# A change to a kernel

A Trainium2 kernel in raw Bass. Each change is traced through the code before it is run; then its result is given, and at the end why.

## The inputs

From the reference program:

~~~python
D_MODEL = 1024
BATCH = 1
SEQ = 256
DEPTH = 1
N_HEADS = 8
HEAD_DIM = 64
ATTN_WIDTH = N_HEADS * HEAD_DIM
ATTN_SCALE = HEAD_DIM ** -0.5
IDX_HEADS = 8
IDX_DIM = 64
IDX_SCALE = (IDX_HEADS ** -0.5) * (IDX_DIM ** -0.5)
TOPK_MAX = 256
Q_BLOCK = 128
CONV_CH = 512
CONV_WIDTH = 31
N_BRANCH = 2
N_BUCKETS = 32
MAX_DISTANCE = 128
N_EXPERTS = 32
TOP_K_EXPERTS = 4
D_EXPERT = 1024
SWIGLU_LIMIT = 7.0
SWIGLU_ALPHA = 1.702
PLE_DIM = 256
LN_EPS = 1e-5
DEEPNORM_ALPHA = (2 * DEPTH) ** 0.25
DEEPNORM_BETA = (8 * DEPTH) ** -0.25
IN_SPLITS = [ATTN_WIDTH, ATTN_WIDTH, ATTN_WIDTH, IDX_HEADS * IDX_DIM, IDX_DIM, IDX_HEADS,
             2 * CONV_CH, D_MODEL, D_MODEL]
IN_COLS = sum(IN_SPLITS)
kernel_name = "hybrid_dsa_conformer_moe_block"
_drawn_inputs = setup_inputs
def setup_inputs(seed: int = 0) -> dict:
    key = jax.random.key(seed)
    ks = jax.random.split(key, 26)
    f32 = jnp.float32
    def nrm(k, shape, fan_in, scale=1.0):
        return jax.random.normal(k, shape, f32) * (scale * fan_in ** -0.5)
    def small(k, shape, s=0.02):
        return jax.random.normal(k, shape, f32) * s
    L = DEPTH
    return {
        "x": jax.random.normal(ks[0], (BATCH, SEQ, D_MODEL), f32),
        "p": jax.random.normal(ks[1], (DEPTH, BATCH, SEQ, PLE_DIM), f32),
        "w_in": nrm(ks[2], (L, D_MODEL, IN_COLS), D_MODEL),
        "b_in": small(ks[3], (L, IN_COLS)),
        "w_o_attn": nrm(ks[4], (L, ATTN_WIDTH, D_MODEL), ATTN_WIDTH),
        "w_dw": nrm(ks[5], (L, CONV_WIDTH, CONV_CH), CONV_WIDTH),
        "b_dw": small(ks[6], (L, CONV_CH)),
        "conv_ln_g": 1.0 + small(ks[7], (L, CONV_CH)),
        "conv_ln_b": small(ks[8], (L, CONV_CH)),
        "w_o_conv": nrm(ks[9], (L, CONV_CH, D_MODEL), CONV_CH),
        "w_out": nrm(ks[10], (L, D_MODEL, D_MODEL), D_MODEL, DEEPNORM_BETA),
        "ln1_g": 1.0 + small(ks[11], (L, D_MODEL)),
        "ln1_b": small(ks[12], (L, D_MODEL)),
        "w_router": nrm(ks[13], (L, D_MODEL, N_EXPERTS), D_MODEL),
        "b_router": small(ks[14], (L, N_EXPERTS), 0.01),
        "w_gate_up": nrm(ks[15], (L, N_EXPERTS, D_MODEL, 2 * D_EXPERT), D_MODEL),
        "b_gate_up": small(ks[16], (L, N_EXPERTS, 2 * D_EXPERT)),
        "w_down": nrm(ks[17], (L, N_EXPERTS, D_EXPERT, D_MODEL), D_EXPERT, DEEPNORM_BETA),
        "b_down": small(ks[18], (L, N_EXPERTS, D_MODEL)),
        "w_ple_gate": nrm(ks[19], (L, D_MODEL, D_MODEL), D_MODEL),
        "w_ple_proj": nrm(ks[20], (L, PLE_DIM, D_MODEL), PLE_DIM, DEEPNORM_BETA),
        "ln2_g": 1.0 + small(ks[21], (L, D_MODEL)),
        "ln2_b": small(ks[22], (L, D_MODEL)),
        "rel_bias": small(ks[23], (N_BUCKETS, N_HEADS), 0.5),
    }
def setup_inputs(seed=0):
    import zlib
    import numpy as np
    out = dict(_drawn_inputs(seed))
    spreads = {}
    factors = {'b_dw': 3.281,
     'conv_ln_g': 4.217,
     'conv_ln_b': 4.547,
     'b_router': 3.382,
     'b_gate_up': 8.0,
     'b_down': 6.627,
     'ln2_g': 2.748,
     'ln2_b': 2.828}
    for name, (base, spread) in spreads.items():
        noise = np.random.default_rng([zlib.crc32(name.encode()), seed]).standard_normal(out[name].shape)
        drawn = base * np.exp(spread * noise) if base else spread * noise
        out[name] = __import__('jax').numpy.asarray(drawn.astype(out[name].dtype))
    for name, factor in factors.items():
        out[name] = (out[name] * factor).astype(out[name].dtype)
    return out
~~~

## The kernel

This version passes the check below. Parts that the changes do not touch are left out, as marked.

~~~python
import concourse.bass as bass
from concourse import mybir
from contextlib import ExitStack
import math
import numpy as np
D, S, P = 1024, 256, 128
NT = S // P
KD = D // P
H, HD = 8, 64
TOPK = min(256, S // 4)
IDX_SCALE = (8 ** -0.5) * (64 ** -0.5)
CW, CC = 31, 512
NB = 32
NE, TOPE = 32, 4
PD = 256
CAP = 64
LIMIT, SW_ALPHA = 7.0, 1.702
EPS = 1e-5
ALPHA = 2 ** 0.25
NEG = -1.0e30
BELOW = -3.0e38
TAKEN = -3.4e38
Q0, K0, V0, QI0 = 0, 512, 1024, 1536
KI0, WI0, CA0, CG0, GA0, GC0, IN_COLS = 2048, 2112, 2120, 2632, 3144, 4168, 5192
NS = 12
SLOT = 2048
CW256 = 256
FRONT = ([("in", QI0, 256), ("in", QI0 + 256, 256), ("in", KI0, 72)]
# ... lines 29 to 33 left out
NF = len(FRONT)
CPE = 12
NCHUNK = NF + NE * CPE
TILES = ["qi"] * 4 + ["q"] * 4 + ["k"] * 4 + ["a", "a", "g", "g"] * 2 + ["ga"] * 8 + ["gc"] * 8
def rel_bucket_onehot():
    dist = (S - 1) - np.arange(S + P)
    d = np.maximum(dist, 1).astype(np.float32)
    large = 16 + (np.log(d / np.float32(16)) / np.float32(math.log(128 / 16)) * np.float32(16)).astype(np.int32)
    bucket = np.where(dist < 16, dist, np.minimum(large, NB - 1))
    return ((bucket[None, :] == np.arange(NB)[:, None]) & (dist >= 0)[None, :]).astype(np.float32)
BANK_ORDER = (0, 2, 1, 3)
class Tally:
    def __init__(self, start=0):
        self.n = start
    def up(self, k=1):
        self.n += k
        return self.n
def program(nc, x, xT, pT, w_in, bT, bki, b_in, w_oa, w_oc, w_out, dwT, convT, ln1g, ln1b, w_r, b_r,
            w_gu, bguT, w_dn, b_dn, w_pg, w_pp, ln2g, ln2b, relb, onehot, out, table, counts_dram):
    F32, I32, U32 = mybir.dt.float32, mybir.dt.int32, mybir.dt.uint32
    ALU, ACT, AX = mybir.AluOpType, mybir.ActivationFunctionType, mybir.AxisListType
    ctx = ExitStack()
    with ctx:
        def sb(name, shape, dt=F32):
            return ctx.enter_context(nc.sbuf_tensor(name, shape, dt))
        def sem(name):
            return ctx.enter_context(nc.semaphore(name))
        ring = sb("ring", [P, NS, SLOT])
        arena = sb("arena", [P, 27400])
        bank = [ctx.enter_context(nc.psum_tensor(f"bank{i}", [P, 512], F32)) for i in range(8)]
        def view(at, n):
            return arena[:, at:at + n]
# ... lines 66 to 75 left out
        U = CW - 1 + S
# ... lines 77 to 95 left out
        XT = view(o, 1024).rearrange("p (k q c) -> p k q c", k=KD, q=2)
        hsb = view(o + 1024, 2048)
        gt = view(o + 3072, 512).rearrange("p (f c) -> p f c", f=8)
        up = view(o + 3584, 512).rearrange("p (f c) -> p f c", f=8)
        sg = view(o + 4096, 512).rearrange("p (f c) -> p f c", f=8)
        act_sb = view(o + 4608, 512).rearrange("p (f c) -> p f c", f=8)
        ysb = view(o + 5120, 1024)
        G2 = view(o + 6144, 512).rearrange("p (q t) -> p q t", q=2)
        sel = view(o + 6656, 256).rearrange("p (t q c) -> p t q c", t=NT, q=2)
# ... lines 105 to 107 left out
        ident, flip, upper, ones = (view(o + P * j, P) for j in range(4))
        o += 512
        iota_c = view(o, CAP)
        iota_e = view(o + 64, NE)
# ... lines 112 to 126 left out
        NEP = NE + 2
        mask = view(o + 392, NT * NEP).rearrange("p (t e) -> p t e", t=NT)
        gate = view(o + 460, NT * NEP).rearrange("p (t e) -> p t e", t=NT)
        slot1 = view(o + 528, NT * NEP).rearrange("p (t e) -> p t e", t=NT)
        rl = view(o + 596, NT * NE).rearrange("p (t e) -> p t e", t=NT)
        br = view(o + 660, NE)
        bgu = view(o + 692, NE * 16).rearrange("p (e f) -> p e f", e=NE)
        selg = view(o + 1204, 512).rearrange("p (q t h c) -> p q t h c", q=2, t=NT, h=2)
        assert o + 1716 <= 27400
        relb_sb = sb("relb_sb", [NB, H])
        oneh_sb = sb("oneh_sb", [NB, S + P])
        tab_sb = sb("tab_sb", [H, S + P])
        wr_sb = sb("wr_sb", [P, KD, NE])
        idxu = sb("idxu", [P, NT, 8], U32)
        cnt_i = sb("cnt_i", [P, NE], I32)
        bd_sb = view(15736, 1024)[0:NE, :]
        gT_sb = view(16760, 256)[0:NE, :]
        pT_sb = view(17016, 512).rearrange("p (k t) -> p k t", k=2)
        wpp_sb = view(6144, 2048).rearrange("p (k d) -> p k d", k=2)
        vb = view(13688, 512)
        arrived = [sem(f"slot{i}_arrived") for i in range(NS)]
        chunk_used = sem("chunk_used")
        small_in = sem("small_in")
# ... lines 150 to 152 left out
        consts = sem("consts")
        pool_chain = sem("pool_chain")
# ... lines 155 to 174 left out
        var1, std1, x1_ready = sem("var1"), sem("std1"), sem("x1_ready")
        xt_done, x1T_out = sem("x1T_done"), sem("x1T_out")
        rl_done, rl_shift, rl_exp = sem("rl_done"), sem("rl_shift"), sem("rl_exp")
        mask_ready, cum_done, cnt_ready, cnt_out = sem("mask_ready"), sem("cum_done"), sem("cnt_ready"), sem("cnt_out")
        selg_ready, selg_part, sel_ready = sem("selg_ready"), sem("selg_part"), sem("sel_ready")
        gath_done, xt_half, xt_ready = sem("gath_done"), sem("xt_half"), sem("xt_ready")
        gT_done, gT_out, bias_done, acc_out = sem("gT_done"), sem("gT_out"), sem("bias_done"), sem("acc_out")
        sgt_done, g2_out, gu_done, h_out = sem("sgt_done"), sem("g2_out"), sem("gu_done"), sem("h_out")
        comb_done, t_done, t_read = sem("comb_done"), sem("t_done"), sem("t_read")
        sw_biased, sw_summed, sw_prod = sem("sw_biased"), sem("sw_summed"), sem("sw_prod")
        sig_in, sig_out, act_ready = sem("sig_in"), sem("sig_out"), sem("act_ready")
        d_done, y_half, y_sb_out = sem("d_done"), sem("y_half"), sem("y_sb_out")
# ... lines 187 to 189 left out
        def wslot(i):
            return ring[:, i % NS, :]
# ... lines 192 to 213 left out
        def expert_used(e, c):
            if c == KD - 1:
                return gu_done, e * 4 + 4
            if c == CPE - 1:
                return d_done, e + 1
            return chunk_used, e * (CPE - 2) + (c + 1 if c < KD else c)
        def expert_slot(c):
            w = wslot(NF + c)
            return w if c < KD else w.rearrange("p (k d) -> p k d", k=2)
        with nc.Block() as block:
            @block.sync
            def _(sp):
                sp.dma_start(xT_sb, xT.rearrange("(k p) t -> p k t", p=P)).then_inc(xT_in, 16)
                for i, (what, c0, n) in enumerate(FRONT):
                    if i >= NS:
                        sp.wait_ge(*front_used(i - NS))
                    sp.dma_start(w_view(i), src[what][:, c0:c0 + n].rearrange("(k p) c -> p k c", p=P)
                                 ).then_inc(arrived[i % NS], 16)
                for c in range(CPE):
                    i = NF + c
                    sp.wait_ge(*front_used(i - NS))
                    sp.dma_start(expert_slot(c), expert_chunk(0, c)).then_inc(arrived[i % NS], 16)
            @block.gpsimd
            def _(g):
                n = Tally()
                g.memset(ident, 0.0).then_inc(pool_chain, 1)
                g.memset(flip, 0.0).then_inc(pool_chain, 1)
                g.memset(upper, 1.0).then_inc(pool_chain, 1)
                g.memset(u_sb[:, :, 0:CW - 1], 0.0).then_inc(consts, 1)
                g.memset(ones, 1.0).then_inc(consts, 1)
                g.memset(epsc, EPS).then_inc(consts, 1)
                g.memset(mask[:, :, :], 0.0).then_inc(consts, 1)
                g.memset(gate[:, :, :], 0.0).then_inc(consts, 1)
                g.memset(slot1[:, :, :], 0.0).then_inc(consts, 1)
                g.iota(iota_c, [[1, CAP]], base=1, channel_multiplier=0,
                       allow_small_or_imprecise_dtypes=True).then_inc(consts, 1)
                g.iota(iota_e, [[1, NE]], base=0, channel_multiplier=0,
                       allow_small_or_imprecise_dtypes=True).then_inc(consts, 1)
                g.wait_ge(pool_chain, 3)
                g.affine_select(out=ident, in_=ident, compare_op=ALU.not_equal, fill=1.0, base=0,
                                pattern=[[-1, P]], channel_multiplier=1).then_inc(consts, 1)
                g.affine_select(out=flip, in_=flip, compare_op=ALU.not_equal, fill=1.0, base=-(P - 1),
                                pattern=[[1, P]], channel_multiplier=1).then_inc(consts, 1)
                g.affine_select(out=upper, in_=upper, compare_op=ALU.is_gt, fill=0.0, base=0,
                                pattern=[[1, P]], channel_multiplier=-1).then_inc(consts, 1)
                g.wait_ge(relu_used, 2 * H)
                g.affine_select(out=score[:, 0:P], in_=score[:, 0:P], compare_op=ALU.is_ge, fill=BELOW,
                                base=0, pattern=[[-1, P]], channel_multiplier=1).then_inc(score_masked, 1)
                g.affine_select(out=score[:, P:3 * P], in_=score[:, P:3 * P], compare_op=ALU.is_ge, fill=BELOW,
                                base=P, pattern=[[-1, S]], channel_multiplier=1).then_inc(score_masked, 1)
                g.wait_ge(chosen, 1)
                g.affine_select(out=amask[:, 0:P], in_=amask[:, 0:P], compare_op=ALU.is_ge, fill=NEG,
                                base=0, pattern=[[-1, P]], channel_multiplier=1).then_inc(amask_ready, 1)
                g.affine_select(out=amask[:, P:3 * P], in_=amask[:, P:3 * P], compare_op=ALU.is_ge, fill=NEG,
                                base=P, pattern=[[-1, S]], channel_multiplier=1).then_inc(amask_ready, 1)
            @block.tensor
            def _(pe):
# ... lines 271 to 417 left out
                pe.matmul(bank[5][:, 0:NE], upper, mask[:, 0, 0:NE], start=True, stop=True)
                pe.matmul(bank[5][:, NE:2 * NE], upper, mask[:, 1, 0:NE], start=True, stop=False)
                pe.matmul(bank[5][:, NE:2 * NE], ones, mask[:, 0, 0:NE], start=False, stop=True)
                pe.matmul(bank[5][:, 2 * NE:3 * NE], ones, mask[:, 0, 0:NE], start=True, stop=False)
                pe.matmul(bank[5][:, 2 * NE:3 * NE], ones, mask[:, 1, 0:NE], start=False, stop=True).then_inc(cum_done, 1)
            @block.scalar
            def _(a):
                a.dma_start(relb_sb[:, :], relb).then_inc(relb_in, 16)
                a.dma_start(oneh_sb[:, :], onehot).then_inc(relb_in, 16)
                a.dma_start(bT_sb, bT).then_inc(small_in, 16)
                a.dma_start(bki_sb, bki).then_inc(small_in, 16)
                a.dma_start(bwi, b_in[WI0:WI0 + 8].partition_broadcast(P)).then_inc(small_in, 16)
                a.dma_start(vb, b_in[V0:V0 + 512].partition_broadcast(P)).then_inc(small_in, 16)
                a.dma_start(dw, dwT.rearrange("p (a j) -> p a j", a=4)).then_inc(small_in, 16)
                a.dma_start(cv, convT.rearrange("p (j a) -> p j a", j=3)).then_inc(small_in, 16)
                a.dma_start(wr_sb[:, :, :], w_r.rearrange("(k p) e -> p k e", p=P)).then_inc(small_in, 16)
# ... lines 434 to 440 left out
                a.wait_ge(tab_out, 16)
                skew = bass.AP(tensor=table.tensor, offset=0, ap=[[1, P], [S + P, H], [1, S]])
                a.dma_start(hankel, skew).then_inc(hankel_in, 16)
                a.wait_ge(small_in, 16 * 9)
                cnt = Tally()
                def evac(dst, func, bias, scale=1.0):
                    n = cnt.n
                    a.wait_ge(tile_done, n + 1)
                    a.activation(dst, bank[n % 4][:, 0:S], func, bias=bias, scale=scale).then_inc(tile_out, 1)
                    cnt.up()
# ... lines 451 to 496 left out
                a.wait_ge(centred, 1)
                a.activation(cg, cy, ACT.Square).then_inc(sq_ready, 1)
                a.wait_ge(var_done, 1)
                a.wait_ge(consts, 11)
                a.activation(relu[:, 0, 0:S], bank[5][:, 0:S], ACT.Sqrt, bias=epsc, scale=1.0 / CC).then_inc(std_ready, 1)
                a.wait_ge(norm_ready, 4)
                a.activation(cg, cy, ACT.Sigmoid).then_inc(csig_ready, 1)
                a.wait_ge(merged_ready, 8)
                a.dma_start(pT_sb, pT.rearrange("(k p) t -> p k t", p=P)).then_inc(ple_in, 16)
# ... lines 506 to 521 left out
                            i.then_inc(a_chain, 1)
                a.wait_ge(rl_shift, 2)
                a.activation(rl[:, :, :], rl[:, :, :], ACT.Exp).then_inc(rl_exp, 1)
                a.wait_ge(cnt_ready, 1)
                a.dma_start(counts_dram, cnt_i[0:1, :]).then_inc(cnt_out, 16)
                a.wait_ge(cnt_out, 16)
            @block.vector
            def _(v):
                c = Tally()
                v.wait_ge(small_in, 16 * 9)
                nc.vector.tensor_scalar(bq, bT_sb[:, 4:8], 0.125, None, ALU.mult).then_inc(bq_ready, 1)
                v.wait_ge(wi_done, 2)
                nc.vector.tensor_tensor(wsc, bank[7][:, 0:16].rearrange("p (t h) -> p t h", t=NT),
# ... lines 535 to 574 left out
                for t, (lo, n) in enumerate(((0, P), (P, S))):
                    nc.vector.tensor_reduce(mx[:, t, :], logit[:, :, lo:lo + n], AX.X, ALU.max).then_inc(v_chain, 1)
                    v.wait_ge(v_chain, c.up())
                    nc.vector.tensor_scalar(mx[:, t, :], mx[:, t, :], -1.0, None, ALU.mult).then_inc(max_ready, 1)
                v.wait_ge(consts, 11)
                for a in range(2):
                    v.wait_ge(tile_out, 16 + 4 * a)
                    nc.vector.tensor_tensor(u_sb[:, 2 * a:2 * a + 2, CW - 1:U], cy[:, 2 * a:2 * a + 2, :],
# ... lines 583 to 691 left out
                for t in range(NT):
                    nc.vector.scalar_tensor_tensor(slot1[:, t, 0:NE], bank[5][:, t * NE:(t + 1) * NE], 1.0,
                                                   mask[:, t, 0:NE], ALU.add, ALU.mult).then_inc(v_chain, 1)
                    c.up()
                nc.vector.tensor_copy(cnt_i[:, :], bank[5][:, 2 * NE:3 * NE]).then_inc(cnt_ready, 1)
        def gather(pe, experts):
            for k in range(KD):
                for t in range(NT):
                    mm = pe.matmul(bank[4 + k // 4][:, (k % 4) * P:(k % 4 + 1) * P], x1[:, t, k * P:(k + 1) * P],
                                   sel[:, t, :, :], start=(t == 0), stop=(t == NT - 1))
            return mm
        def gate_up(pe, w, k, q, done=None):
            a = (k % 2) * CAP
            for n in BANK_ORDER:
                mm = pe.matmul(bank[n][a:a + CAP, :], XT[:, k, q, :], w[:, n * 512:(n + 1) * 512],
                               start=(k < 2), stop=(k >= KD - 2))
                if k == KD - 1:
                    mm.then_inc(done, 1)
            return mm
        def turn(pe, hh):
            for g in range(2):
                for f in range(4):
                    at = g * 1024 + (4 * hh + f) * P
                    mm = pe.transpose(bank[4 + 2 * hh + g][:, f * P:(f + 1) * P], hsb[:, at:at + P], ident)
            return mm
        def down(pe, w, f, kk):
            a = (f % 2) * CAP
            for n in range(2):
                mm = pe.matmul(bank[6 + n][a:a + CAP, :], act_sb[:, f, :], w[:, kk * 1024 + n * 512:kk * 1024 + (n + 1) * 512],
                               start=(f < 2), stop=(f >= 6))
            return mm
        def combine(pe, q, j):
            return pe.matmul(bank[4 + j % 2][:, :], G2[:, q, (j // 2) * P:(j // 2 + 1) * P],
                             ysb[:, (j % 2) * 512:(j % 2) * 512 + 512], start=True, stop=True)
        def acc_part(j):
            return acc[:, j // 2, (j % 2) * 512:(j % 2) * 512 + 512]
        def halves(b):
            return bank[b][:, :].rearrange("p (f h c) -> p f h c", f=4, h=2)
        def swiglu(v, e, hh, n):
# ... lines 731 to 749 left out
            nc.vector.tensor_tensor(act_sb[:, fs, :], up[:, fs, :], sg[:, fs, :], ALU.mult).then_inc(act_ready, 1)
        def bgu_of(e, g, hh):
            at = g * 8 + 4 * hh
            return bgu[:, bass.ds(e, 1), at:at + 4].rearrange("p e f -> p (e f)").unsqueeze(2)
        with nc.Block() as block:
            @block.sync
            def _(sp):
                def load(e, c):
                    sp.wait_ge(*expert_used(e - 1, c))
                    if c < KD:
                        w = w_gu[bass.ds(e, 1), c * P:(c + 1) * P, :]
                        w = w.rearrange("e p d -> (e p) d")
                        dst = wslot(NF + c)
                    else:
                        w = w_dn[bass.ds(e, 1), (c - KD) * 256:(c - KD + 1) * 256, :]
                        w = w.rearrange("e (k p) d -> (e p) k d", p=P)
                        dst = wslot(NF + c).rearrange("p (k d) -> p k d", k=2)
                    sp.dma_start(dst, w).then_inc(arrived[(NF + c) % NS], 16)
                with sp.Fori(1, NE) as e:
                    for c in range(CPE):
                        load(e, c)
                for j in range(4):
                    i = NCHUNK + j
                    sp.wait_ge(*expert_used(NE - 1, j))
                    sp.dma_start(wslot(i).rearrange("p (k c) -> p k c", k=KD),
                                 w_pg[:, j * 256:(j + 1) * 256].rearrange("(k p) c -> p k c", p=P)
                                 ).then_inc(arrived[i % NS], 16)
            @block.gpsimd
            def _(g):
                g.memset(ysb, 0.0).then_inc(y_sb_out, 1)
                g.memset(G2[:, 1, :], 0.0).then_inc(g2_out, 1)
            @block.tensor
            def _(pe):
                pe.wait_ge(selg_ready, 1)
                gather(pe, 0).then_inc(gath_done, 1)
                for t in range(NT):
                    mm = pe.transpose(bank[6][0:NE, t * P:(t + 1) * P], gate[:, t, 0:NE], ident)
                mm.then_inc(gT_done, 1)
# ... lines 788 to 793 left out
                with pe.Fori(0, NE // 2) as i:
                    for q in range(2):
# ... lines 796 to 820 left out
                        if q == 1:
                            pe.wait_ge(selg_ready, i + 2)
                            pe.wait_ge(t_read, e * 2 + 1)
                            gather(pe, 0).then_inc(gath_done, 1)
                        pe.wait_ge(t_read, e * 2 + 2)
                        for f in range(8):
                            ch = NF + KD + f // 2
# ... lines 828 to 841 left out
            def _(a):
                a.dma_start(lng, ln2g.partition_broadcast(P)).then_inc(ln_in, 16)
                a.dma_start(lnb, ln2b.partition_broadcast(P)).then_inc(ln_in, 16)
                def xt_out(n):
                    a.wait_ge(gath_done, n)
                    for b in range(2):
                        a.activation(XT[:, 4 * b:4 * b + 4, :, :],
                                     bank[4 + b][:, :].rearrange("p (k q c) -> p k q c", k=4, q=2),
                                     ACT.Identity).then_inc(xt_half if b == 0 else xt_ready, 1)
                xt_out(1)
                a.wait_ge(gT_done, 1)
                a.activation(gT_sb, bank[6][0:NE, 0:S], ACT.Identity).then_inc(gT_out, 1)
                with a.Fori(0, NE // 2) as i:
                    for q in range(2):
                        e = i * 2 + q
                        a.wait_ge(sgt_done, e + 1)
                        a.activation(G2[:, q, :], bank[4][:, 0:S], ACT.Identity).then_inc(g2_out, 1)
                        for n, b in enumerate(BANK_ORDER):
                            a.wait_ge(gu_done, e * 4 + (n + 1))
                            a.activation(hsb[:, b * 512:(b + 1) * 512], bank[b][:, :], ACT.Identity).then_inc(h_out, 1)
                        for hh in range(2):
                            a.wait_ge(sig_in, e * 2 + (hh + 1))
                            a.activation(sg[:, 4 * hh:4 * hh + 4, :], gt[:, 4 * hh:4 * hh + 4, :], ACT.Sigmoid,
                                         scale=SW_ALPHA).then_inc(sig_out, 1)
                        if q == 1:
                            xt_out(i + 2)
                        a.wait_ge(d_done, e + 1)
                        for n in range(2):
                            a.activation(ysb[:, n * 512:(n + 1) * 512], bank[6 + n][:, :], ACT.Identity
                                         ).then_inc(y_half if n == 0 else y_sb_out, 1)
            @block.vector
            def _(v):
                def select(first, n0):
                    nc.vector.tensor_tensor(sel[:, :, :, :],
                                            iota_c.unsqueeze(1).unsqueeze(1).to_broadcast([P, NT, 2, CAP]),
                                            slot1[:, :, bass.ds(first, 2)].unsqueeze(3).to_broadcast([P, NT, 2, CAP]),
                                            ALU.is_equal).then_inc(sel_ready, 1)
                    v.wait_ge(sel_ready, n0)
                    for q in range(2):
                        for t in range(NT):
                            nc.vector.tensor_tensor(
                                selg[:, q, t, :, :], sel[:, t, q:q + 1, :].to_broadcast([P, 2, CAP]),
                                gate[:, t, bass.ds(first + q, 1)].unsqueeze(2).to_broadcast([P, 2, CAP]),
                                ALU.mult).then_inc(selg_ready if (q, t) == (1, 1) else selg_part, 1)
                select(0, 1)
                for j in range(4):
                    v.wait_ge(bias_done, j + 1)
                    nc.vector.scalar_tensor_tensor(acc_part(j), x1[:, j // 2, (j % 2) * 512:(j % 2) * 512 + 512], ALPHA,
                                                   bank[j][:, :], ALU.mult, ALU.add).then_inc(acc_out, 1)
                with v.Fori(0, NE // 2) as i:
                    for q in range(2):
                        e = i * 2 + q
                        if q == 1:
                            v.wait_ge(sgt_done, e + 1)
                            select(e + 1, i + 2)
                        for j in range(4):
                            v.wait_ge(comb_done, e * 4 + (j + 1))
                            v.wait_ge(acc_out, e * 4 + (j + 1))
                            nc.vector.tensor_tensor(acc_part(j), bank[4 + j % 2][:, :], acc_part(j), ALU.add
                                                    ).then_inc(acc_out, 1)
                        for hh in range(2):
                            swiglu(v, e, hh, e * 2 + (hh + 1))
                for j in range(4):
                    v.wait_ge(comb_done, 4 * NE + j + 1)
                    v.wait_ge(acc_out, 4 * NE + j + 1)
                    nc.vector.tensor_tensor(acc_part(j), bank[4 + j % 2][:, :], acc_part(j), ALU.add
                                            ).then_inc(acc_out, 1)
        with nc.Block() as block:
            @block.tensor
            def _(pe):
                for t in range(NT):
                    for k in range(KD):
                        mm = pe.transpose(bank[2 * t + k // 4][:, (k % 4) * P:(k % 4 + 1) * P],
                                          acc[:, t, k * P:(k + 1) * P], ident)
                        if k % 4 == 3:
                            mm.then_inc(hT_done, 1)
                for t in range(NT):
                    pe.wait_ge(hT_out, 2 * t + 2)
                    for j in range(4):
                        i = NCHUNK + j
                        if t == 0:
                            wait_chunk(pe, i)
                        w = wslot(i).rearrange("p (k c) -> p k c", k=KD)
                        for k in range(KD):
                            mm = pe.matmul(bank[4 + 2 * t + j // 2][:, (j % 2) * 256:(j % 2) * 256 + 256],
                                           hT[:, k, t * P:(t + 1) * P], w[:, k, :], start=(k == 0), stop=(k == KD - 1))
                        if j % 2 == 1:
                            mm.then_inc(pg_done, 1)
            @block.scalar
            def _(a):
                for n in range(4):
                    a.wait_ge(hT_done, n + 1)
                    a.activation(hT[:, 4 * (n % 2):4 * (n % 2) + 4, (n // 2) * P:(n // 2 + 1) * P],
                                 bank[n][:, :].rearrange("p (k t) -> p k t", k=4), ACT.Identity).then_inc(hT_out, 1)
                for n in range(4):
                    a.wait_ge(pg_done, n + 1)
                    a.activation(pge[:, n // 2, (n % 2) * 512:(n % 2) * 512 + 512], bank[4 + n][:, :], ACT.Sigmoid
                                 ).then_inc(pge_ready, 1)
                for t in range(NT):
                    a.wait_ge(var2, t + 1)
                    a.activation(rstd[:, t:t + 1], mv[:, t, 1:2], ACT.Sqrt, bias=epsc).then_inc(std2, 1)
            @block.vector
            def _(v):
                c = Tally()
                for t in range(NT):
                    for j in range(2):
                        at = slice(j * 512, (j + 1) * 512)
                        v.wait_ge(pge_ready, 2 * t + j + 1)
                        nc.vector.tensor_tensor(pge[:, t, at], pge[:, t, at], pple[:, t, at], ALU.mult).then_inc(t_chain, 1)
                        v.wait_ge(t_chain, c.up())
                        nc.vector.tensor_tensor(pge[:, t, at], pge[:, t, at], acc[:, t, at], ALU.add).then_inc(t_chain, 1)
                        v.wait_ge(t_chain, c.up())
                        nc.vector.bn_stats(stats[:, t, j, :], pge[:, t, at]).then_inc(t_chain, 1)
                        v.wait_ge(t_chain, c.up())
                    nc.vector.bn_aggr(mv[:, t, :], stats[:, t, :, :]).then_inc(var2, 1)
                    v.wait_ge(std2, t + 1)
                    nc.vector.reciprocal(rstd[:, t:t + 1], rstd[:, t:t + 1]).then_inc(t_chain, 1)
                    v.wait_ge(t_chain, c.up())
                    nc.vector.tensor_scalar(pge[:, t, :], pge[:, t, :], mv[:, t, 0:1], rstd[:, t:t + 1],
                                            ALU.subtract, ALU.mult).then_inc(t_chain, 1)
                    v.wait_ge(t_chain, c.up())
                    v.wait_ge(ln_in, 64)
                    nc.vector.tensor_tensor(pge[:, t, :], pge[:, t, :], lng, ALU.mult).then_inc(t_chain, 1)
                    v.wait_ge(t_chain, c.up())
                    nc.vector.tensor_tensor(pge[:, t, :], pge[:, t, :], lnb, ALU.add).then_inc(out_ready, 1)
            @block.sync
            def _(sp):
                for t in range(NT):
                    sp.wait_ge(out_ready, t + 1)
                    sp.dma_start(out[t * P:(t + 1) * P, :], pge[:, t, :]).then_inc(out_done, 16)
                sp.wait_ge(out_done, 32)
_INS = ["x", "xT", "pT", "w_in", "bT", "bki", "b_in", "w_oa", "w_oc", "w_out", "dwT", "convT", "ln1g", "ln1b", "w_r",
        "b_r", "w_gu", "bguT", "w_dn", "b_dn", "w_pg", "w_pp", "ln2g", "ln2b", "relb", "onehot"]
def kernel(x, p, w_in, b_in, w_o_attn, w_dw, b_dw, conv_ln_g, conv_ln_b, w_o_conv, w_out, ln1_g, ln1_b,
           w_router, b_router, w_gate_up, b_gate_up, w_down, b_down, w_ple_gate, w_ple_proj, ln2_g, ln2_b, rel_bias):
    import numpy as _np
# ... lines 978 to 980 left out
    def rows(a):
        return _np.asarray(a).reshape(-1, P).T
# ... lines 983 to 992 left out
        "w_gu": w_gate_up[0], "bguT": rows(_np.asarray(b_gate_up[0]).reshape(-1)), "w_dn": w_down[0],
        "b_dn": b_down[0], "w_pg": w_ple_gate[0], "w_pp": w_ple_proj[0], "ln2g": ln2_g[0], "ln2b": ln2_b[0],
        "relb": rel_bias, "onehot": rel_bucket_onehot(),
    }
    nc = _bacc.Bacc("TRN2", target_bir_lowering=False, num_devices=1)
    arrays, args = {}, []
    for name in _INS:
        a = _np.ascontiguousarray(given[name])
        arrays[f"in_{name}"] = a
        args.append(nc.dram_tensor(f"in_{name}", a.shape, _mybir.dt.from_np(a.dtype), kind="ExternalInput").ap())
    out = nc.dram_tensor("out_0", (S, D), _mybir.dt.float32, kind="ExternalOutput").ap()
    table = nc.dram_tensor("bias_table", (H, S + P), _mybir.dt.float32, kind="Internal").ap()
    counts = nc.dram_tensor("expert_counts", (1, NE), _mybir.dt.int32, kind="Internal").ap()
    program(nc, *args, out, table, counts)
    r = _run(nc, [arrays], core_ids=[0])
    return r.results[0]["out_0"].reshape(1, S, D)
~~~

## The check

Each version is built for the chip and then run in the instruction-level simulator with its race detector on. The run must end, and the outputs must be finite and agree with the reference within bounds. A version can fail by a data race, a semaphore race, a deadlock, NaN or inf, wrong values, a read of memory that it has not written, or a refusal by the build. The simulator fills memory that was never written with NaN and refuses most reads of bytes that still belong to an earlier tile.

## Change 1, to the kernel above

~~~diff
--- before.py
+++ after.py
@@ -20,6 +20,9 @@
 NEG = -1.0e30
 BELOW = -3.0e38
 TAKEN = -3.4e38
+NPASS = S // CAP
+MORE = (NPASS - 1) * NE
+LIST = NT * P * TOPE // CAP
 Q0, K0, V0, QI0 = 0, 512, 1024, 1536
 KI0, WI0, CA0, CG0, GA0, GC0, IN_COLS = 2048, 2112, 2120, 2632, 3144, 4168, 5192
 NS = 12
@@ -41,7 +44,10 @@
     large = 16 + (np.log(d / np.float32(16)) / np.float32(math.log(128 / 16)) * np.float32(16)).astype(np.int32)
     bucket = np.where(dist < 16, dist, np.minimum(large, NB - 1))
     return ((bucket[None, :] == np.arange(NB)[:, None]) & (dist >= 0)[None, :]).astype(np.float32)
+OV_SLOTS = [(NCHUNK + 4 + j) % NS for j in range(NS - 4)]
 BANK_ORDER = (0, 2, 1, 3)
+def further_passes():
+    return np.stack([np.repeat(np.arange(1, NPASS) * CAP, NE), np.tile(np.arange(NE), NPASS - 1)], axis=1).astype(np.float32)
 class Tally:
     def __init__(self, start=0):
         self.n = start
@@ -49,7 +55,7 @@
         self.n += k
         return self.n
 def program(nc, x, xT, pT, w_in, bT, bki, b_in, w_oa, w_oc, w_out, dwT, convT, ln1g, ln1b, w_r, b_r,
-            w_gu, bguT, w_dn, b_dn, w_pg, w_pp, ln2g, ln2b, relb, onehot, out, table, counts_dram):
+            w_gu, bguT, w_dn, b_dn, w_pg, w_pp, ln2g, ln2b, relb, onehot, passes, out, table):
     F32, I32, U32 = mybir.dt.float32, mybir.dt.int32, mybir.dt.uint32
     ALU, ACT, AX = mybir.AluOpType, mybir.ActivationFunctionType, mybir.AxisListType
     ctx = ExitStack()
@@ -132,13 +138,17 @@
         br = view(o + 660, NE)
         bgu = view(o + 692, NE * 16).rearrange("p (e f) -> p e f", e=NE)
         selg = view(o + 1204, 512).rearrange("p (q t h c) -> p q t h c", q=2, t=NT, h=2)
-        assert o + 1716 <= 27400
+        need = view(o + 1716, 1)[0:MORE, :]
+        pass_c = view(o + 1717, 2)[0:MORE, :]
+        above, expert_no = pass_c[:, 0:1], pass_c[:, 1:2]
+        place = view(o + 1719, LIST)[0:MORE, :]
+        assert o + 1735 <= 27400
         relb_sb = sb("relb_sb", [NB, H])
         oneh_sb = sb("oneh_sb", [NB, S + P])
         tab_sb = sb("tab_sb", [H, S + P])
         wr_sb = sb("wr_sb", [P, KD, NE])
         idxu = sb("idxu", [P, NT, 8], U32)
-        cnt_i = sb("cnt_i", [P, NE], I32)
+        more = sb("more", [1, LIST + 1], I32)
         bd_sb = view(15736, 1024)[0:NE, :]
         gT_sb = view(16760, 256)[0:NE, :]
         pT_sb = view(17016, 512).rearrange("p (k t) -> p k t", k=2)
@@ -175,7 +185,10 @@
         var1, std1, x1_ready = sem("var1"), sem("std1"), sem("x1_ready")
         xt_done, x1T_out = sem("x1T_done"), sem("x1T_out")
         rl_done, rl_shift, rl_exp = sem("rl_done"), sem("rl_shift"), sem("rl_exp")
-        mask_ready, cum_done, cnt_ready, cnt_out = sem("mask_ready"), sem("cum_done"), sem("cnt_ready"), sem("cnt_out")
+        mask_ready, cum_done, more_ready = sem("mask_ready"), sem("cum_done"), sem("more_ready")
+        rank_done, list_done = sem("rank_done"), sem("list_done")
+        ov_in = [sem(f"ov{i}_in") for i in range(len(OV_SLOTS))]
+        slot_moved = sem("slot_moved")
         selg_ready, selg_part, sel_ready = sem("selg_ready"), sem("selg_part"), sem("sel_ready")
         gath_done, xt_half, xt_ready = sem("gath_done"), sem("xt_half"), sem("xt_ready")
         gT_done, gT_out, bias_done, acc_out = sem("gT_done"), sem("gT_out"), sem("bias_done"), sem("acc_out")
@@ -220,6 +233,19 @@
         def expert_slot(c):
             w = wslot(NF + c)
             return w if c < KD else w.rearrange("p (k d) -> p k d", k=2)
+        def ov_slot(c):
+            w = ring[:, OV_SLOTS[c % len(OV_SLOTS)], :]
+            return w if c < KD else w.rearrange("p (k d) -> p k d", k=2)
+        def ov_arrived(r, c):
+            NO = len(OV_SLOTS)
+            if c % NO >= CPE - NO:
+                return r * 16 + 16
+            return r * 32 + (16 if c < NO else 32)
+        def expert_source(e, c):
+            if c < KD:
+                return w_gu[bass.ds(e, 1), c * P:(c + 1) * P, :].rearrange("e p d -> (e p) d")
+            w = w_dn[bass.ds(e, 1), (c - KD) * 256:(c - KD + 1) * 256, :]
+            return w.rearrange("e (k p) d -> (e p) k d", p=P)
         with nc.Block() as block:
             @block.sync
             def _(sp):
@@ -418,13 +444,23 @@
                 pe.matmul(bank[5][:, 0:NE], upper, mask[:, 0, 0:NE], start=True, stop=True)
                 pe.matmul(bank[5][:, NE:2 * NE], upper, mask[:, 1, 0:NE], start=True, stop=False)
                 pe.matmul(bank[5][:, NE:2 * NE], ones, mask[:, 0, 0:NE], start=False, stop=True)
-                pe.matmul(bank[5][:, 2 * NE:3 * NE], ones, mask[:, 0, 0:NE], start=True, stop=False)
-                pe.matmul(bank[5][:, 2 * NE:3 * NE], ones, mask[:, 1, 0:NE], start=False, stop=True).then_inc(cum_done, 1)
+                for j in range(NPASS - 1):
+                    for t in range(NT):
+                        mm = pe.matmul(bank[6][j * NE:(j + 1) * NE, 0:1], mask[:, t, 0:NE], ones[:, 0:1],
+                                       start=(t == 0), stop=(t == NT - 1))
+                mm.then_inc(cum_done, 1)
+                pe.wait_ge(more_ready, 1)
+                pe.matmul(bank[7][0:MORE, 0:1], upper[0:MORE, 0:MORE], need, start=True, stop=True).then_inc(rank_done, 1)
+                pe.wait_ge(more_ready, 2)
+                pe.matmul(bank[6][0:1, 0:LIST], expert_no, place, start=True, stop=True)
+                pe.matmul(bank[6][0:1, LIST:LIST + 1], need, ones[0:MORE, 0:1], start=True, stop=True
+                          ).then_inc(list_done, 1)
             @block.scalar
             def _(a):
                 a.dma_start(relb_sb[:, :], relb).then_inc(relb_in, 16)
                 a.dma_start(oneh_sb[:, :], onehot).then_inc(relb_in, 16)
                 a.dma_start(bT_sb, bT).then_inc(small_in, 16)
+                a.dma_start(pass_c, passes).then_inc(small_in, 16)
                 a.dma_start(bki_sb, bki).then_inc(small_in, 16)
                 a.dma_start(bwi, b_in[WI0:WI0 + 8].partition_broadcast(P)).then_inc(small_in, 16)
                 a.dma_start(vb, b_in[V0:V0 + 512].partition_broadcast(P)).then_inc(small_in, 16)
@@ -441,7 +477,7 @@
                 a.wait_ge(tab_out, 16)
                 skew = bass.AP(tensor=table.tensor, offset=0, ap=[[1, P], [S + P, H], [1, S]])
                 a.dma_start(hankel, skew).then_inc(hankel_in, 16)
-                a.wait_ge(small_in, 16 * 9)
+                a.wait_ge(small_in, 16 * 10)
                 cnt = Tally()
                 def evac(dst, func, bias, scale=1.0):
                     n = cnt.n
@@ -522,13 +558,10 @@
                             i.then_inc(a_chain, 1)
                 a.wait_ge(rl_shift, 2)
                 a.activation(rl[:, :, :], rl[:, :, :], ACT.Exp).then_inc(rl_exp, 1)
-                a.wait_ge(cnt_ready, 1)
-                a.dma_start(counts_dram, cnt_i[0:1, :]).then_inc(cnt_out, 16)
-                a.wait_ge(cnt_out, 16)
             @block.vector
             def _(v):
                 c = Tally()
-                v.wait_ge(small_in, 16 * 9)
+                v.wait_ge(small_in, 16 * 10)
                 nc.vector.tensor_scalar(bq, bT_sb[:, 4:8], 0.125, None, ALU.mult).then_inc(bq_ready, 1)
                 v.wait_ge(wi_done, 2)
                 nc.vector.tensor_tensor(wsc, bank[7][:, 0:16].rearrange("p (t h) -> p t h", t=NT),
@@ -693,8 +726,14 @@
                     nc.vector.scalar_tensor_tensor(slot1[:, t, 0:NE], bank[5][:, t * NE:(t + 1) * NE], 1.0,
                                                    mask[:, t, 0:NE], ALU.add, ALU.mult).then_inc(v_chain, 1)
                     c.up()
-                nc.vector.tensor_copy(cnt_i[:, :], bank[5][:, 2 * NE:3 * NE]).then_inc(cnt_ready, 1)
-        def gather(pe, experts):
+                nc.vector.tensor_tensor(need, bank[6][0:MORE, 0:1], above, ALU.is_gt).then_inc(more_ready, 1)
+                v.wait_ge(more_ready, 1)
+                v.wait_ge(rank_done, 1)
+                nc.vector.tensor_scalar(place, iota_e[0:MORE, 0:LIST], bank[7][0:MORE, 0:1], need, ALU.is_equal, ALU.mult
+                                        ).then_inc(more_ready, 1)
+                v.wait_ge(list_done, 1)
+                nc.vector.tensor_copy(more[:, :], bank[6][0:1, 0:LIST + 1])
+        def gather(pe):
             for k in range(KD):
                 for t in range(NT):
                     mm = pe.matmul(bank[4 + k // 4][:, (k % 4) * P:(k % 4 + 1) * P], x1[:, t, k * P:(k + 1) * P],
@@ -751,20 +790,24 @@
         def bgu_of(e, g, hh):
             at = g * 8 + 4 * hh
             return bgu[:, bass.ds(e, 1), at:at + 4].rearrange("p e f -> p (e f)").unsqueeze(2)
+        def select(v, first, n0):
+            nc.vector.tensor_tensor(sel[:, :, :, :],
+                                    iota_c.unsqueeze(1).unsqueeze(1).to_broadcast([P, NT, 2, CAP]),
+                                    slot1[:, :, bass.ds(first, 2)].unsqueeze(3).to_broadcast([P, NT, 2, CAP]),
+                                    ALU.is_equal).then_inc(sel_ready, 1)
+            v.wait_ge(sel_ready, n0)
+            for q in range(2):
+                for t in range(NT):
+                    nc.vector.tensor_tensor(
+                        selg[:, q, t, :, :], sel[:, t, q:q + 1, :].to_broadcast([P, 2, CAP]),
+                        gate[:, t, bass.ds(first + q, 1)].unsqueeze(2).to_broadcast([P, 2, CAP]),
+                        ALU.mult).then_inc(selg_ready if (q, t) == (1, 1) else selg_part, 1)
         with nc.Block() as block:
             @block.sync
             def _(sp):
                 def load(e, c):
                     sp.wait_ge(*expert_used(e - 1, c))
-                    if c < KD:
-                        w = w_gu[bass.ds(e, 1), c * P:(c + 1) * P, :]
-                        w = w.rearrange("e p d -> (e p) d")
-                        dst = wslot(NF + c)
-                    else:
-                        w = w_dn[bass.ds(e, 1), (c - KD) * 256:(c - KD + 1) * 256, :]
-                        w = w.rearrange("e (k p) d -> (e p) k d", p=P)
-                        dst = wslot(NF + c).rearrange("p (k d) -> p k d", k=2)
-                    sp.dma_start(dst, w).then_inc(arrived[(NF + c) % NS], 16)
+                    sp.dma_start(expert_slot(c), expert_source(e, c)).then_inc(arrived[(NF + c) % NS], 16)
                 with sp.Fori(1, NE) as e:
                     for c in range(CPE):
                         load(e, c)
@@ -781,7 +824,7 @@
             @block.tensor
             def _(pe):
                 pe.wait_ge(selg_ready, 1)
-                gather(pe, 0).then_inc(gath_done, 1)
+                gather(pe).then_inc(gath_done, 1)
                 for t in range(NT):
                     mm = pe.transpose(bank[6][0:NE, t * P:(t + 1) * P], gate[:, t, 0:NE], ident)
                 mm.then_inc(gT_done, 1)
@@ -821,7 +864,7 @@
                         if q == 1:
                             pe.wait_ge(selg_ready, i + 2)
                             pe.wait_ge(t_read, e * 2 + 1)
-                            gather(pe, 0).then_inc(gath_done, 1)
+                            gather(pe).then_inc(gath_done, 1)
                         pe.wait_ge(t_read, e * 2 + 2)
                         for f in range(8):
                             ch = NF + KD + f // 2
@@ -871,19 +914,7 @@
                                          ).then_inc(y_half if n == 0 else y_sb_out, 1)
             @block.vector
             def _(v):
-                def select(first, n0):
-                    nc.vector.tensor_tensor(sel[:, :, :, :],
-                                            iota_c.unsqueeze(1).unsqueeze(1).to_broadcast([P, NT, 2, CAP]),
-                                            slot1[:, :, bass.ds(first, 2)].unsqueeze(3).to_broadcast([P, NT, 2, CAP]),
-                                            ALU.is_equal).then_inc(sel_ready, 1)
-                    v.wait_ge(sel_ready, n0)
-                    for q in range(2):
-                        for t in range(NT):
-                            nc.vector.tensor_tensor(
-                                selg[:, q, t, :, :], sel[:, t, q:q + 1, :].to_broadcast([P, 2, CAP]),
-                                gate[:, t, bass.ds(first + q, 1)].unsqueeze(2).to_broadcast([P, 2, CAP]),
-                                ALU.mult).then_inc(selg_ready if (q, t) == (1, 1) else selg_part, 1)
-                select(0, 1)
+                select(v, 0, 1)
                 for j in range(4):
                     v.wait_ge(bias_done, j + 1)
                     nc.vector.scalar_tensor_tensor(acc_part(j), x1[:, j // 2, (j % 2) * 512:(j % 2) * 512 + 512], ALPHA,
@@ -893,7 +924,7 @@
                         e = i * 2 + q
                         if q == 1:
                             v.wait_ge(sgt_done, e + 1)
-                            select(e + 1, i + 2)
+                            select(v, e + 1, i + 2)
                         for j in range(4):
                             v.wait_ge(comb_done, e * 4 + (j + 1))
                             v.wait_ge(acc_out, e * 4 + (j + 1))
@@ -906,6 +937,96 @@
                     v.wait_ge(acc_out, 4 * NE + j + 1)
                     nc.vector.tensor_tensor(acc_part(j), bank[4 + j % 2][:, :], acc_part(j), ALU.add
                                             ).then_inc(acc_out, 1)
+        NO = len(OV_SLOTS)
+        with nc.Block() as block:
+            @block.sync
+            def _(sp):
+                n_more = sp.value_load(more[0:1, LIST:LIST + 1], min_val=0, max_val=LIST)
+                with sp.If(n_more > 0):
+                    with sp.Fori(0, n_more) as r:
+                        e = sp.value_load(more[0:1, bass.ds(r, 1)], min_val=0, max_val=NE - 1)
+                        for c in range(CPE):
+                            if c >= NO:
+                                sp.wait_ge(*expert_used(r + NE, c - NO))
+                            else:
+                                sp.wait_ge(*expert_used(r + (NE - 1), c + NO if c < CPE - NO else c))
+                            sp.dma_start(ov_slot(c), expert_source(e, c)).then_inc(ov_in[c % NO], 16)
+            @block.tensor
+            def _(pe):
+                n_more = pe.value_load(more[0:1, LIST:LIST + 1], min_val=0, max_val=LIST)
+                with pe.If(n_more > 0):
+                    with pe.Fori(0, n_more) as r:
+                        pe.wait_ge(selg_ready, r + (NE // 2 + 2))
+                        for t in range(NT):
+                            mm = pe.transpose(bank[4][:, t * P:(t + 1) * P],
+                                              selg[:, 0, t, :, :].rearrange("p h c -> p (h c)"), ident)
+                        mm.then_inc(sgt_done, 1)
+                        pe.wait_ge(g2_out, r + (NE + 2))
+                        gather(pe).then_inc(gath_done, 1)
+                        pe.wait_ge(xt_ready, r + (NE // 2 + 2))
+                        for k in range(KD):
+                            pe.wait_ge(ov_in[k % NO], ov_arrived(r, k))
+                            mm = gate_up(pe, ring[:, OV_SLOTS[k % NO], :], k, 0, gu_done)
+                            if k < KD - 1:
+                                mm.then_inc(chunk_used, 1)
+                        pe.wait_ge(h_out, r * 4 + (4 * NE + 4))
+                        for hh in range(2):
+                            turn(pe, hh).then_inc(t_done, 1)
+                        pe.wait_ge(t_read, r * 2 + (2 * NE + 2))
+                        pe.wait_ge(act_ready, r * 2 + (2 * NE + 2))
+                        for f in range(8):
+                            c = KD + f // 2
+                            if f % 2 == 0:
+                                pe.wait_ge(ov_in[c % NO], ov_arrived(r, c))
+                            mm = down(pe, ring[:, OV_SLOTS[c % NO], :], f, f % 2)
+                            if f % 2 == 1 and f < 7:
+                                mm.then_inc(chunk_used, 1)
+                        mm.then_inc(d_done, 1)
+                        pe.wait_ge(y_sb_out, r + (NE + 2))
+                        for j in range(4):
+                            if j >= 2:
+                                pe.wait_ge(acc_out, r * 4 + (4 * NE + 7 + j))
+                            combine(pe, 0, j).then_inc(comb_done, 1)
+            @block.scalar
+            def _(a):
+                n_more = a.value_load(more[0:1, LIST:LIST + 1], min_val=0, max_val=LIST)
+                with a.If(n_more > 0):
+                    with a.Fori(0, n_more) as r:
+                        a.wait_ge(sgt_done, r + (NE + 1))
+                        a.activation(G2[:, 0, :], bank[4][:, 0:S], ACT.Identity).then_inc(g2_out, 1)
+                        a.wait_ge(gath_done, r + (NE // 2 + 2))
+                        for b in range(2):
+                            a.activation(XT[:, 4 * b:4 * b + 4, :, :],
+                                         bank[4 + b][:, :].rearrange("p (k q c) -> p k q c", k=4, q=2),
+                                         ACT.Identity).then_inc(xt_half if b == 0 else xt_ready, 1)
+                        for n, b in enumerate(BANK_ORDER):
+                            a.wait_ge(gu_done, r * 4 + (4 * NE + n + 1))
+                            a.activation(hsb[:, b * 512:(b + 1) * 512], bank[b][:, :], ACT.Identity).then_inc(h_out, 1)
+                        for hh in range(2):
+                            a.wait_ge(sig_in, r * 2 + (2 * NE + hh + 1))
+                            a.activation(sg[:, 4 * hh:4 * hh + 4, :], gt[:, 4 * hh:4 * hh + 4, :], ACT.Sigmoid,
+                                         scale=SW_ALPHA).then_inc(sig_out, 1)
+                        a.wait_ge(d_done, r + (NE + 1))
+                        for n in range(2):
+                            a.activation(ysb[:, n * 512:(n + 1) * 512], bank[6 + n][:, :], ACT.Identity
+                                         ).then_inc(y_half if n == 0 else y_sb_out, 1)
+            @block.vector
+            def _(v):
+                n_more = v.value_load(more[0:1, LIST:LIST + 1], min_val=0, max_val=LIST)
+                with v.If(n_more > 0):
+                    with v.Fori(0, n_more) as r:
+                        e = v.value_load(more[0:1, bass.ds(r, 1)], min_val=0, max_val=NE - 1)
+                        nc.vector.tensor_scalar(slot1[:, :, bass.ds(e, 1)], slot1[:, :, bass.ds(e, 1)], float(CAP),
+                                                None, ALU.subtract).then_inc(slot_moved, 1)
+                        v.wait_ge(slot_moved, r + 1)
+                        select(v, e, r + (NE // 2 + 2))
+                        for hh in range(2):
+                            swiglu(v, e, hh, r * 2 + (2 * NE + hh + 1))
+                        for j in range(4):
+                            v.wait_ge(comb_done, r * 4 + (4 * NE + 5 + j))
+                            v.wait_ge(acc_out, r * 4 + (4 * NE + 5 + j))
+                            nc.vector.tensor_tensor(acc_part(j), bank[4 + j % 2][:, :], acc_part(j), ALU.add
+                                                    ).then_inc(acc_out, 1)
         with nc.Block() as block:
             @block.tensor
             def _(pe):
@@ -971,7 +1092,7 @@
                     sp.dma_start(out[t * P:(t + 1) * P, :], pge[:, t, :]).then_inc(out_done, 16)
                 sp.wait_ge(out_done, 32)
 _INS = ["x", "xT", "pT", "w_in", "bT", "bki", "b_in", "w_oa", "w_oc", "w_out", "dwT", "convT", "ln1g", "ln1b", "w_r",
-        "b_r", "w_gu", "bguT", "w_dn", "b_dn", "w_pg", "w_pp", "ln2g", "ln2b", "relb", "onehot"]
+        "b_r", "w_gu", "bguT", "w_dn", "b_dn", "w_pg", "w_pp", "ln2g", "ln2b", "relb", "onehot", "passes"]
 def kernel(x, p, w_in, b_in, w_o_attn, w_dw, b_dw, conv_ln_g, conv_ln_b, w_o_conv, w_out, ln1_g, ln1_b,
            w_router, b_router, w_gate_up, b_gate_up, w_down, b_down, w_ple_gate, w_ple_proj, ln2_g, ln2_b, rel_bias):
     import numpy as _np
@@ -993,6 +1114,7 @@
         "w_gu": w_gate_up[0], "bguT": rows(_np.asarray(b_gate_up[0]).reshape(-1)), "w_dn": w_down[0],
         "b_dn": b_down[0], "w_pg": w_ple_gate[0], "w_pp": w_ple_proj[0], "ln2g": ln2_g[0], "ln2b": ln2_b[0],
         "relb": rel_bias, "onehot": rel_bucket_onehot(),
+        "passes": further_passes(),
     }
     nc = _bacc.Bacc("TRN2", target_bir_lowering=False, num_devices=1)
     arrays, args = {}, []
@@ -1002,7 +1124,6 @@
         args.append(nc.dram_tensor(f"in_{name}", a.shape, _mybir.dt.from_np(a.dtype), kind="ExternalInput").ap())
     out = nc.dram_tensor("out_0", (S, D), _mybir.dt.float32, kind="ExternalOutput").ap()
     table = nc.dram_tensor("bias_table", (H, S + P), _mybir.dt.float32, kind="Internal").ap()
-    counts = nc.dram_tensor("expert_counts", (1, NE), _mybir.dt.int32, kind="Internal").ap()
-    program(nc, *args, out, table, counts)
+    program(nc, *args, out, table)
     r = _run(nc, [arrays], core_ids=[0])
     return r.results[0]["out_0"].reshape(1, S, D)
~~~

### Trace

1. The hunks in order.
   - Constants: `NPASS = 256//64 = 4`, `MORE = 96`, `LIST = 2*128*4//64 = 16`.
   - `OV_SLOTS` holds eight ring slots, and `further_passes()` is a [96, 2] float32 input.
   - `program` gains `passes` and loses `counts_dram`.
   - Arena views `need`, `pass_c` and `place` sit at o+1716 to o+1735. `more` [1, 17] int32 replaces `cnt_i`.
   - `cnt_ready`, `cnt_out` go. `more_ready`, `rank_done`, `list_done`, eight `ov_in` and `slot_moved` come.
   - The first block's PE tail uses banks 6 and 7 instead of bank 5 columns 64:96.
   - ScalarE adds one DMA on `small_in`, and the two printed waits go from 9 to 10 times 16. Its counts DMA is removed.
   - VectorE's tail builds `need`, `place` and `more`.
   - `select` and `expert_source` are hoisted, and `gather` loses an unused argument.
   - A new block loops `n_more` times over sp, pe, a and v.

2. Space. The ring is 98304 B per partition and the arena 109600 B. The rest is 32 + 1536 + 1536 + 1024 + 64 + 68, giving 212164 B. The Trainium skill gives about 208 KiB usable, about 212,800 B, so about 650 B remain; `more` is 60 B smaller than `cnt_i`. The arena assertion depends on `o`, whose value is in left-out lines.

3. Is `small_in` counted right? Seven printed DMAs raise it before the change, and the old total is 9, so two are in left-out lines. With `pass_c` the total is 10, and both printed waits say `16 * 10`. A waiter in left-out lines cannot be checked. VectorE has seen all 160 before anything reads `above`, and PE reads `expert_no` only after `more_ready`, which follows from that wait.

4. The counts. For j = 0, 1, 2 the output is `bank[6][j*32:(j+1)*32, 0:1]`, start partitions 0, 32, 64, with a K=128, M=32, N=1 product. Does a later `start` disturb an earlier group? Each j is in its own quadrant and finishes t=0, t=1 before the next, and the Trainium skill's PSUM page scopes the clear to bank and quadrant. `cum_done` gets one increment on the last matmul, so the earlier bank 5 matmuls have completed too, since matmuls complete in program order.

5. The list. `need[j*32+e] = count[e] > 64*(j+1)`, matching `repeat(arange(1,4)*64, 32)`. It has one PSUM and one SBUF tensor input, which is legal. `upper` keeps 1 where column minus partition is above 0, so the bank 7 product is an exclusive rank. `place` compares `iota_e[0:96, 0:16]` with that rank and multiplies by `need`. Its two pointer scalars are both fp32, and PSUM scalars do not count as tensor inputs. `expert_no` [96, 1] against `place` [96, 16] gives [1, 16], and `need` against ones gives [1, 1] at column 16.

6. Is the list long enough? There are 1024 assignments, and every extra pass needs 64 full slots before it, so the total is below 16. `more` is fully written: unused list entries are 0.

7. Ordering of that tail. `need` is written, `more_ready` 1, PE rank, `rank_done`, VectorE `place`, `more_ready` 2, PE overwrites bank 6, `list_done`, copy. VectorE's read of bank 6 precedes `more_ready` 1, so the overwrite is ordered. VectorE also waits `more_ready` 1 itself before using `need`, which closes the same-engine hazard. `iota_e` is covered by VectorE's `consts` wait of 11, and eleven increments are printed. Most earlier users of banks 6 and 7 are in left-out lines, though PE reaches this point after the mask exists.

8. Who orders `more` with `value_load`? The copy has no increment. Two Block ends lie between; the code also hands `acc` from VectorE to PE's transposes across a Block end without a semaphore, so the Block end is what orders such accesses. Within the new block `more` is only read.

9. Entry values of the new loop. `selg_ready` and `sel_ready` end at 1 + 16 = 17; r=0 asks for 18. `gath_done` and `xt_ready` are also 17, and 18 is asked. `g2_out` is 1 + 32 = 33, and 34 is asked. `gu_done` is 128; ScalarE asks for 129 to 132. `h_out` 132, `t_read` and `act_ready` 66, `d_done` 33 and `y_sb_out` 34 all follow the same per-expert counts. `sgt_done` is taken as 32 from ScalarE's last wait, e + 1 = 32; its increment is in left-out lines.

10. Accumulator. `acc_out` ends at 4 + 128 + 4 = 136 and `comb_done` at 132. VectorE at r=0 asks `comb_done` 133 + j and `acc_out` 133 + j; the latter is exactly the previous write of part j. PE asks 137 for j=2 and 138 for j=3, which are the reads that free banks 4 and 5. For r=1 each value rises by 4, matching four increments.

11. Can PE overwrite bank 4 or 5 at r=1 while VectorE still adds j=2 or 3? PE's transpose waits `selg_ready` 19, raised by a VectorE instruction behind those adds in a strict FIFO queue and behind a `slot_moved` wait. Gather then waits `g2_out` 35, so bank 4 has been read. `turn` waits for all four `h_out`, and by then `xt_ready` has covered banks 4 and 5. `down` into banks 6 and 7 waits `t_read`; ScalarE's earlier reads are covered by `y_sb_out` before the previous combine.

12. Ring. Slot j previously held expert chunk 4+j, distinct from the four `w_pg` slots. Chunks 0 to 3 wait on the last pass's chunks 8 to 11, chunks 4 to 7 on their own predecessors, and chunks 8 to 11 on this pass's chunks 0 to 3. `chunk_used` rises 7 + 3 = 10 a pass, equal to `CPE - 2`. `ov_in` of slots 0 to 3 rises 32 a pass, of slots 4 to 7 16, as `ov_arrived` says. Chunk c+8 is issued only after PE used c, so two DMAs on one semaphore never overlap. For r=0 SP can issue eight loads without PE, so no cycle forms.

13. Repeated experts. `need` is ordered with j outermost, so pass 1 of an expert precedes pass 2. Subtracting 64 maps slots 65..128 to 1..64; unrouted tokens go negative and never match. `select` reads columns e and e+1, at most 32 of 34, and its second half feeds XT q=1 and selg q=1, which the loop does not use. The last trip r ≤ 15 stays inside `more`.

14. `swiglu` is left out. The loop gives it the true expert for the bias and n = 2r + 65 + hh for counts, and the printed callers use n in that role. With `n_more` zero, `If` skips the loop and no semaphore is expected later.

15. Weighing. No fault follows from the printed lines. The riskiest access is the reuse of banks 4 and 5 at the loop's seam, closed by `pe.wait_ge(selg_ready, r + (NE // 2 + 2))` behind VectorE's adds. Residual risk lies in the register-bounded loop, the hidden `o` and any hidden `small_in` waiter. The forecast is a pass.

Verdict before the run: it passes the check (chance of passing: 82 in 100).

### Result

The version passed the check.

## Why change 1 passed

A near version failed with a data race:

~~~text
RaceCondition: Serialization hazard (Pool instruction with Q7 core 0 writing SBUF partitions 32-47 then Pool instruction with Q7 core 2 writing SBUF partitions 32-47): the earlier instruction is Pool instruction #19 and engine Pool is only synchronized with Pool instructions through #16 when the current instruction issues; two Q7 cores both reading, or both writing, the same 16 SBUF partitions at the same time can corrupt data and hang the Pool engine (seen on trn2 hardware). Make the Pool engine wait for the earlier instruction's completion before it issues the current one.
Earlier instruction:
[cut]
~~~

From that version to this one (the hunks that bear on the fault; 11 others are left out):

~~~diff
--- before.py
+++ after.py
@@ -47,4 +47,6 @@
 OV_SLOTS = [(NCHUNK + 4 + j) % NS for j in range(NS - 4)]
 BANK_ORDER = (0, 2, 1, 3)
+def further_passes():
+    return np.stack([np.repeat(np.arange(1, NPASS) * CAP, NE), np.tile(np.arange(NE), NPASS - 1)], axis=1).astype(np.float32)
 class Tally:
     def __init__(self, start=0):
@@ -137,5 +139,7 @@
         bgu = view(o + 692, NE * 16).rearrange("p (e f) -> p e f", e=NE)
         selg = view(o + 1204, 512).rearrange("p (q t h c) -> p q t h c", q=2, t=NT, h=2)
-        need, above, expert_no = (view(o + 1716 + j, 1)[0:MORE, :] for j in range(3))
+        need = view(o + 1716, 1)[0:MORE, :]
+        pass_c = view(o + 1717, 2)[0:MORE, :]
+        above, expert_no = pass_c[:, 0:1], pass_c[:, 1:2]
         place = view(o + 1719, LIST)[0:MORE, :]
         assert o + 1735 <= 27400
@@ -270,16 +274,7 @@
                 g.iota(iota_c, [[1, CAP]], base=1, channel_multiplier=0,
                        allow_small_or_imprecise_dtypes=True).then_inc(consts, 1)
-                g.iota(expert_no, [[0, 1]], base=0, channel_multiplier=1,
-                       allow_small_or_imprecise_dtypes=True).then_inc(pool_chain, 1)
-                g.wait_ge(pool_chain, 4)
-                for j in range(NPASS - 1):
-                    a_ = slice(j * NE, (j + 1) * NE)
-                    g.memset(above[a_, :], float((j + 1) * CAP)).then_inc(consts, 1)
-                    if j:
-                        g.tensor_scalar(expert_no[a_, :], expert_no[a_, :], float(j * NE), None, ALU.subtract
-                                        ).then_inc(consts, 1)
                 g.iota(iota_e, [[1, NE]], base=0, channel_multiplier=0,
                        allow_small_or_imprecise_dtypes=True).then_inc(consts, 1)
-                g.wait_ge(pool_chain, 4)
+                g.wait_ge(pool_chain, 3)
                 g.affine_select(out=ident, in_=ident, compare_op=ALU.not_equal, fill=1.0, base=0,
                                 pattern=[[-1, P]], channel_multiplier=1).then_inc(consts, 1)
@@ -466,4 +461,5 @@
                 a.dma_start(oneh_sb[:, :], onehot).then_inc(relb_in, 16)
                 a.dma_start(bT_sb, bT).then_inc(small_in, 16)
+                a.dma_start(pass_c, passes).then_inc(small_in, 16)
                 a.dma_start(bki_sb, bki).then_inc(small_in, 16)
                 a.dma_start(bwi, b_in[WI0:WI0 + 8].partition_broadcast(P)).then_inc(small_in, 16)
@@ -566,5 +562,5 @@
             def _(v):
                 c = Tally()
-                v.wait_ge(small_in, 16 * 9)
+                v.wait_ge(small_in, 16 * 10)
                 nc.vector.tensor_scalar(bq, bT_sb[:, 4:8], 0.125, None, ALU.mult).then_inc(bq_ready, 1)
                 v.wait_ge(wi_done, 2)
~~~

The place most easily broken is the per-row constants `above` and `expert_no`, whose patterns step (`above`) or restart (`expert_no`) every 32 partitions. The near version built them on Pool with operands starting at partitions 0, 32 and 64 (`above[a_, :]`, `expert_no[a_, :]`), then issued `g.iota(iota_e, ...)`, which starts at 0.

Q7 cores are counted from the operand's start partition. Core 0 therefore writes 32-47 for the slice starting at 32, while core 2 writes 32-47 for a full-height operand. The message names exactly that pair and partition range. Likely the earlier one, #19, is the `tensor_scalar` on `expert_no[32:64]` and the later one is `iota_e`; the names are cut. The following `g.wait_ge(pool_chain, 4)` stood after `iota_e`, and the offset writes did not increment `pool_chain`.

Here `further_passes()` computes the table on the host, `a.dma_start(pass_c, passes)` writes all 96 rows, and `v.wait_ge(small_in, 16 * 10)` precedes their use. The printed Pool instructions all start at partition 0, so each 16-partition group keeps one core.

On a chip. No chip run of this version is shown, and a pass in the simulator leaves that open.

The trace in hindsight. The forecast was right. Steps 9 to 12 decided it by recounting semaphores, banks and ring slots; step 3 closed the new DMA. Step 7 counted Pool's `consts` increments, but no step examined which Q7 cores write which partitions, where the near version failed.

Step 12 is false for the first trip in "chunks 4 to 7 on their own predecessors". By its own map, `OV_SLOTS` 4 to 7 then hold chunks 8 to 11 of the last expert, while the waits name chunks 4 to 7. SP's earlier waits for c = 0 to 3 cover them, because they name chunks 8 to 11 and come first on SP.

The pass settles for the simulator the hidden `o` and any unseen `small_in` waiter. Steps 9 and 14 rested partly on left-out lines.

To carry over. When Pool instructions write constants at different start partitions, work out which Q7 core writes each 16-partition group in each of them, and check for a completion wait or an explicit drain between any two that give one group to different cores.
